# Moving two of the four per-turn weight-block sums of the SwiGLU down projection from the Vector engine to accumulating DMAs on the GpSimd queue

A Trainium2 kernel in raw Bass, reviewed for correctness before it was run.

## The reference

~~~python
import math
import jax, jax.numpy as jnp
from jax import lax
import numpy as np
D_MODEL = 2048
BATCH = 1
SEQ = 512
DEPTH = 1
N_MIXERS = 2
NSA_HEADS = 16
NSA_GROUPS = 4
NSA_HEAD_DIM = 128
NSA_REP = NSA_HEADS // NSA_GROUPS
CMP_LEN = 32
CMP_STRIDE = 16
SEL_BLOCK = 64
N_SELECT = 16
WINDOW = 512
Q_BLOCK = 128
NSA_IN = NSA_HEADS * NSA_HEAD_DIM + 6 * NSA_GROUPS * NSA_HEAD_DIM + 3 * NSA_HEADS
ML_HEADS = 8
ML_V_DIM = D_MODEL // ML_HEADS
ML_QK_DIM = ML_V_DIM // 2
ML_CHUNK = 64
ML_IN = 2 * ML_HEADS * ML_QK_DIM + 2 * ML_HEADS * ML_V_DIM + 2 * ML_HEADS
D_FF = -(-8 * D_MODEL // (3 * 256)) * 256
EPS = 1e-6
NEG_INIT = -1e30
kernel_name = 'hybrid_nsa_mlstm_swiglu_trunk'
def rms_norm(x, g):
    x32 = x.astype(jnp.float32)
    y = x32 * lax.rsqrt(jnp.mean(x32 * x32, axis=-1, keepdims=True) + EPS)
    return (y * g.astype(jnp.float32)).astype(x.dtype)
def masked_softmax(s, mask):
    s = jnp.where(mask, s.astype(jnp.float32), -jnp.inf)
    m = jnp.max(s, axis=-1, keepdims=True)
    m = jnp.where(jnp.isfinite(m), m, 0.0)
    p = jnp.exp(s - m)
    return p / jnp.maximum(jnp.sum(p, axis=-1, keepdims=True), 1e-30)
def compress_kv(kv, pos, w1, b1, w2):
    B, S, G, dh = kv.shape
    n_cmp = (S - CMP_LEN) // CMP_STRIDE + 1
    idx = jnp.arange(n_cmp)[:, None] * CMP_STRIDE + jnp.arange(CMP_LEN)[None, :]
    blocks = kv[:, idx] + pos[None, None, :, None, :]
    blocks = jnp.transpose(blocks, (0, 1, 3, 2, 4)).reshape(B, n_cmp, G, CMP_LEN * dh)
    hdn = jax.nn.gelu(blocks @ w1 + b1)
    return hdn @ w2
def nsa_mixer(h, w_in, b_gate, q_g, k_g, cmp_pos, cmp_w1, cmp_b1, cmp_w2, w_out):
    B, S, _ = h.shape
    G, R, dh = NSA_GROUPS, NSA_REP, NSA_HEAD_DIM
    qd, kvd = NSA_HEADS * dh, G * dh
    proj = h @ w_in
    q = rms_norm(proj[..., :qd].reshape(B, S, G, R, dh), q_g)
    kv = proj[..., qd:qd + 6 * kvd].reshape(B, S, 6, G, dh)
    gates = jax.nn.sigmoid(proj[..., qd + 6 * kvd:] + b_gate).reshape(B, S, G, R, 3)
    k_cmp = rms_norm(compress_kv(kv[:, :, 0], cmp_pos[0], cmp_w1[0], cmp_b1[0], cmp_w2[0]), k_g[0])
    v_cmp = compress_kv(kv[:, :, 1], cmp_pos[1], cmp_w1[1], cmp_b1[1], cmp_w2[1])
    k_sel = rms_norm(kv[:, :, 2], k_g[1])
    v_sel = kv[:, :, 3]
    k_win = rms_norm(kv[:, :, 4], k_g[2])
    v_win = kv[:, :, 5]
    n_cmp = k_cmp.shape[1]
    n_sel = S // SEL_BLOCK
    k_top = min(N_SELECT, n_sel)
    cmp_start = jnp.arange(n_cmp) * CMP_STRIDE
    cmp_end = cmp_start + CMP_LEN - 1
    sel_start = jnp.arange(n_sel) * SEL_BLOCK
    overlap = ((cmp_start[:, None] < sel_start[None, :] + SEL_BLOCK)
               & (cmp_start[:, None] + CMP_LEN > sel_start[None, :])).astype(jnp.float32)
    ks_blk = jnp.transpose(k_sel.reshape(B, n_sel, SEL_BLOCK, G, dh), (0, 3, 1, 2, 4))
    vs_blk = jnp.transpose(v_sel.reshape(B, n_sel, SEL_BLOCK, G, dh), (0, 3, 1, 2, 4))
    kw_pad = jnp.pad(k_win, ((0, 0), (WINDOW, 0), (0, 0), (0, 0)))
    vw_pad = jnp.pad(v_win, ((0, 0), (WINDOW, 0), (0, 0), (0, 0)))
    scale = dh ** -0.5
    bi = jnp.arange(B)[:, None, None, None]
    gi = jnp.arange(G)[None, :, None, None]
    jj = jnp.arange(n_sel)
    def block(qb):
        s0 = qb * Q_BLOCK
        t = s0 + jnp.arange(Q_BLOCK)
        qx = lax.dynamic_slice_in_dim(q, s0, Q_BLOCK, axis=1)
        gx = lax.dynamic_slice_in_dim(gates, s0, Q_BLOCK, axis=1)
        s = jnp.einsum('bqgrd,bcgd->bgrqc', qx, k_cmp) * scale
        p_cmp = masked_softmax(s, cmp_end[None, :] <= t[:, None])
        o_cmp = jnp.einsum('bgrqc,bcgd->bqgrd', p_cmp.astype(v_cmp.dtype), v_cmp)
        imp = jnp.einsum('bgrqc,cj->bgqj', p_cmp, overlap)
        cur = t // SEL_BLOCK
        valid = jj[None, :] <= cur[:, None]
        forced = (jj[None, :] == 0) | (jj[None, :] == cur[:, None]) | (jj[None, :] == cur[:, None] - 1)
        score = jnp.where(valid, jnp.where(forced, jnp.inf, imp), -jnp.inf)
        top_val, top_idx = lax.top_k(score, k_top)
        blk_ok = top_val > -jnp.inf
        kg = ks_blk[bi, gi, top_idx]
        vg = vs_blk[bi, gi, top_idx]
        s = jnp.einsum('bqgrd,bgqknd->bgrqkn', qx, kg) * scale
        key_pos = top_idx[..., None] * SEL_BLOCK + jnp.arange(SEL_BLOCK)
        smask = blk_ok[..., None] & (key_pos <= t[None, None, :, None, None])
        nk = k_top * SEL_BLOCK
        p = masked_softmax(s.reshape(B, G, R, Q_BLOCK, nk), smask.reshape(B, G, 1, Q_BLOCK, nk))
        o_sel = jnp.einsum('bgrqm,bgqmd->bqgrd', p.astype(vg.dtype), vg.reshape(B, G, Q_BLOCK, nk, dh))
        kw = lax.dynamic_slice_in_dim(kw_pad, s0, WINDOW + Q_BLOCK, axis=1)
        vw = lax.dynamic_slice_in_dim(vw_pad, s0, WINDOW + Q_BLOCK, axis=1)
        pos = s0 - WINDOW + jnp.arange(WINDOW + Q_BLOCK)
        wmask = (pos[None, :] >= 0) & (pos[None, :] <= t[:, None]) & (t[:, None] - pos[None, :] < WINDOW)
        s = jnp.einsum('bqgrd,bkgd->bgrqk', qx, kw) * scale
        p = masked_softmax(s, wmask)
        o_win = jnp.einsum('bgrqk,bkgd->bqgrd', p.astype(vw.dtype), vw)
        return gx[..., 0:1] * o_cmp + gx[..., 1:2] * o_sel + gx[..., 2:3] * o_win
    out = lax.map(block, jnp.arange(S // Q_BLOCK))
    out = jnp.moveaxis(out, 0, 1).reshape(B, S, NSA_HEADS * dh)
    return out @ w_out
def mlstm_mixer(h, w_in, b_if, out_g, w_out):
    B, S, _ = h.shape
    H, dk, dv, L = ML_HEADS, ML_QK_DIM, ML_V_DIM, ML_CHUNK
    nc = S // L
    proj = (h @ w_in).astype(jnp.float32)
    cuts = [H * dk, 2 * H * dk, 2 * H * dk + H * dv, 2 * H * dk + 2 * H * dv, 2 * H * dk + 2 * H * dv + H]
    q, k, v, o, ig, fg = jnp.split(proj, cuts, axis=-1)
    b_if = b_if.astype(jnp.float32)
    ig = ig + b_if[:H]
    lf = jax.nn.log_sigmoid(fg + b_if[H:])
    def chunks(a, d):
        return jnp.transpose(a.reshape(B, nc, L, H, d), (1, 0, 3, 2, 4))
    qc = chunks(q, dk)
    kc = chunks(k * dk ** -0.5, dk)
    vc = chunks(v, dv)
    igc = jnp.transpose(ig.reshape(B, nc, L, H), (1, 0, 3, 2))
    lfc = jnp.transpose(lf.reshape(B, nc, L, H), (1, 0, 3, 2))
    tril = jnp.tril(jnp.ones((L, L), dtype=bool))
    def step(carry, xs):
        C, n, m = carry
        qx, kx, vx, ix, fx = xs
        b = jnp.cumsum(fx, axis=-1)
        D = jnp.where(tril, b[..., :, None] - b[..., None, :] + ix[..., None, :], -jnp.inf)
        m_inter = b + m[..., None]
        m_t = jnp.maximum(m_inter, jnp.max(D, axis=-1))
        A = jnp.exp(D - m_t[..., None]) * jnp.einsum('bhtd,bhsd->bhts', qx, kx)
        dec = jnp.exp(m_inter - m_t)
        num = jnp.einsum('bhts,bhsv->bhtv', A, vx) + dec[..., None] * jnp.einsum('bhtd,bhdv->bhtv', qx, C)
        den = jnp.sum(A, axis=-1) + dec * jnp.einsum('bhtd,bhd->bht', qx, n)
        hx = num / jnp.maximum(jnp.abs(den), jnp.exp(-m_t))[..., None]
        b_last = b[..., -1]
        g = b_last[..., None] - b + ix
        m_new = jnp.maximum(b_last + m, jnp.max(g, axis=-1))
        w = jnp.exp(g - m_new[..., None])
        cd = jnp.exp(b_last + m - m_new)
        C = cd[..., None, None] * C + jnp.einsum('bhs,bhsd,bhsv->bhdv', w, kx, vx)
        n = cd[..., None] * n + jnp.einsum('bhs,bhsd->bhd', w, kx)
        return (C, n, m_new), hx
    init = (jnp.zeros((B, H, dk, dv), jnp.float32), jnp.zeros((B, H, dk), jnp.float32),
            jnp.full((B, H), NEG_INIT, jnp.float32))
    _, hs = lax.scan(step, init, (qc, kc, vc, igc, lfc))
    hs = jnp.transpose(hs, (1, 0, 3, 2, 4)).reshape(B, S, H, dv)
    hs = rms_norm(hs, out_g.reshape(H, dv)).reshape(B, S, H * dv)
    y = jax.nn.sigmoid(o) * hs
    return y.astype(h.dtype) @ w_out
def swiglu(h, wg, wu, wd):
    return (jax.nn.silu(h @ wg) * (h @ wu)) @ wd
def setup_inputs(seed: int = 0) -> dict:
    key = jax.random.key(seed)
    ks = jax.random.split(key, 24)
    n_nsa = sum(1 for i in range(DEPTH) if i % N_MIXERS == 0)
    n_ml = sum(1 for i in range(DEPTH) if i % N_MIXERS == 1)
    dh = NSA_HEAD_DIM
    f32 = jnp.float32
    def nrm(k, shape, scale):
        return jax.random.normal(k, shape, f32) * scale
    f_bias = jnp.linspace(3.0, 6.0, ML_HEADS, dtype=f32)
    b_if = jnp.concatenate([nrm(ks[14], (n_ml, ML_HEADS), 0.1),
                            f_bias[None, :] + nrm(ks[15], (n_ml, ML_HEADS), 0.1)], axis=-1)
    return {
        'x': nrm(ks[0], (BATCH, SEQ, D_MODEL), 1.0),
        'norm_mix_g': 1.0 + nrm(ks[1], (DEPTH, D_MODEL), 0.02),
        'norm_ffn_g': 1.0 + nrm(ks[2], (DEPTH, D_MODEL), 0.02),
        'nsa_w_in': nrm(ks[3], (n_nsa, D_MODEL, NSA_IN), D_MODEL ** -0.5),
        'nsa_b_gate': nrm(ks[4], (n_nsa, 3 * NSA_HEADS), 0.1),
        'nsa_q_norm_g': 1.0 + nrm(ks[5], (n_nsa, dh), 0.02),
        'nsa_k_norm_g': 1.0 + nrm(ks[6], (n_nsa, 3, dh), 0.02),
        'nsa_cmp_pos': nrm(ks[7], (n_nsa, 2, CMP_LEN, dh), 0.1),
        'nsa_cmp_w1': nrm(ks[8], (n_nsa, 2, CMP_LEN * dh, dh), (CMP_LEN * dh) ** -0.5),
        'nsa_cmp_b1': nrm(ks[9], (n_nsa, 2, dh), 0.02),
        'nsa_cmp_w2': nrm(ks[10], (n_nsa, 2, dh, dh), dh ** -0.5),
        'nsa_w_out': nrm(ks[11], (n_nsa, NSA_HEADS * dh, D_MODEL), (NSA_HEADS * dh) ** -0.5),
        'ml_w_in': nrm(ks[12], (n_ml, D_MODEL, ML_IN), D_MODEL ** -0.5),
        'ml_b_if': b_if,
        'ml_out_norm_g': 1.0 + nrm(ks[13], (n_ml, ML_HEADS * ML_V_DIM), 0.02),
        'ml_w_out': nrm(ks[16], (n_ml, ML_HEADS * ML_V_DIM, D_MODEL), (ML_HEADS * ML_V_DIM) ** -0.5),
        'ffn_w_gate': nrm(ks[17], (DEPTH, D_MODEL, D_FF), D_MODEL ** -0.5),
        'ffn_w_up': nrm(ks[18], (DEPTH, D_MODEL, D_FF), D_MODEL ** -0.5),
        'ffn_w_down': nrm(ks[19], (DEPTH, D_FF, D_MODEL), D_FF ** -0.5),
    }
def reference(x, norm_mix_g, norm_ffn_g, nsa_w_in, nsa_b_gate, nsa_q_norm_g, nsa_k_norm_g,
              nsa_cmp_pos, nsa_cmp_w1, nsa_cmp_b1, nsa_cmp_w2, nsa_w_out,
              ml_w_in, ml_b_if, ml_out_norm_g, ml_w_out,
              ffn_w_gate, ffn_w_up, ffn_w_down):
    for i in range(DEPTH):
        j = i // N_MIXERS
        h = rms_norm(x, norm_mix_g[i])
        if i % N_MIXERS == 0:
            x = x + nsa_mixer(h, nsa_w_in[j], nsa_b_gate[j], nsa_q_norm_g[j], nsa_k_norm_g[j],
                              nsa_cmp_pos[j], nsa_cmp_w1[j], nsa_cmp_b1[j], nsa_cmp_w2[j], nsa_w_out[j])
        else:
            x = x + mlstm_mixer(h, ml_w_in[j], ml_b_if[j], ml_out_norm_g[j], ml_w_out[j])
        h = rms_norm(x, norm_ffn_g[i])
        x = x + swiglu(h, ffn_w_gate[i], ffn_w_up[i], ffn_w_down[i])
    return x
_drawn_inputs = setup_inputs
def setup_inputs(seed=0):
    import zlib
    import numpy as np
    out = dict(_drawn_inputs(seed))
    spreads = {}
    factors = {'norm_mix_g': 8.0,
     'norm_ffn_g': 3.832,
     'nsa_b_gate': 7.011,
     'nsa_q_norm_g': 8.0,
     'nsa_k_norm_g': 8.0,
     'nsa_cmp_b1': 8.0}
    for name, (base, spread) in spreads.items():
        noise = np.random.default_rng([zlib.crc32(name.encode()), seed]).standard_normal(out[name].shape)
        drawn = base * np.exp(spread * noise) if base else spread * noise
        out[name] = __import__('jax').numpy.asarray(drawn.astype(out[name].dtype))
    for name, factor in factors.items():
        out[name] = (out[name] * factor).astype(out[name].dtype)
    return out
~~~

## The kernel before

This version passed the check below.

Parts that the change does not touch are left out, as marked.

~~~python
import concourse.bass as bass
from concourse import mybir
from contextlib import ExitStack
P = 128
S, D = 512, 2048
HEADS, GROUPS, DH = 16, 4, 128
REP = HEADS // GROUPS
CMP_LEN, CMP_STRIDE = 32, 16
N_CMP = (S - CMP_LEN) // CMP_STRIDE + 1
CPAD = 32
SEL_BLOCK, N_SELECT, WINDOW = 64, 16, 512
D_FF = 5632
EPS = 1e-6
MASKED = -2.0 ** 100
FLOOR = -2.0 ** 66
TT = S // P
KD = D // P
QCOL = 0
KVCOL = [HEADS * DH + n * GROUPS * DH for n in range(6)]
GATECOL = HEADS * DH + 6 * GROUPS * DH
NG = 3 * HEADS
UNIT = 1024
RAW, RING = 2, 4
CMP_UNITS = 13
P0, P_UNITS = 2 * CMP_UNITS, 16
A0 = P0 + GROUPS * P_UNITS
B0 = A0 + 24
F0 = B0 + 8
SLABS = D_FF // 512
G_UNITS, QUAD, DOWN = 16, 7, 14
TURN = G_UNITS + DOWN
UPS = [("g", j) for j in range(G_UNITS)]
MIXED = [("g", 0), ("g", 1), ("d", 0), ("d", 1)] \
    + [e for r in range(6) for e in (("g", 2 + r), ("d", 2 + 2 * r), ("d", 3 + 2 * r))] + UPS[8:]
DOWNS = [("d", j) for j in range(DOWN)]
PAIRS = (SLABS - 3) // 2
T3_DONE, T1_DONE, T2_DONE, T4_DONE = 1, 2, 3, 4
S1, S2, S3, N4, M0A, M1A, M1B = range(7)
LEFT = [M0A, M1A, S2, S1, S3, N4, M1B]
LAST = GROUPS - 1
OWN = LAST * REP
STEPS = REP * 2 * TT
HEAD_FILL = [0, 1, 2, 3]
FILL_P = [[4, 5, 6], [7], [], [8], [9], [], [10], [11], [12], [13], [14], [15], [], [], [16], [17],
          [18], [19], [20], [21], [22, 23], [], [24], [25], [26], [], [27], [28], [], [], [29], [30]]
TAIL_P = [31]
FILL_A = [[4, 5], []] + [[h + 6 * c for h in half] for c in range(6) for half in ([6, 7], [8, 9], [10, 11], [])] \
    + [[42], [43], [], [], [44], [45]]
TAIL_A, END_A = [46], 47
V_AT, K_AT, Q_AT = (next(i for i, f in enumerate(FILL_P) if u in f) for u in (7, 15, 23))
KSUM_AT, KB_AT, KB2_AT, QSUM_AT, KSPLIT_AT = 13, 17, 19, 26, STEPS - 2
assert S // SEL_BLOCK <= N_SELECT and WINDOW >= S
assert sum(FILL_P, HEAD_FILL) + TAIL_P == list(range(2 * P_UNITS)) and len(FILL_P) == STEPS
assert sum(FILL_A, HEAD_FILL) + TAIL_A + [END_A] == list(range(48)) and len(FILL_A) == STEPS
def nsa_swiglu_block(nc, x, mix_g, ffn_g, w_in, b_gate, q_g, k_g, cmp_pos, cmp_w1, cmp_b1, cmp_w2,
                     w_out, w_gate, w_up, w_down, out):
    f32, f32r, bf16 = mybir.dt.float32, mybir.dt.float32r, mybir.dt.bfloat16
    ACT, ALU, AX = mybir.ActivationFunctionType, mybir.AluOpType, mybir.AxisListType
    NC4 = N_CMP * GROUPS
    ctx = ExitStack()
    with ctx:
        def sb(name, shape, dt=f32):
            return ctx.enter_context(nc.sbuf_tensor(name, shape, dt))
        def over(name, shape, at, dt=f32):
            return nc.alloc_sbuf_tensor_at(name, shape, dt, offset=at)
        def sem(name):
            return ctx.enter_context(nc.semaphore(name))
# ... lines 68 to 77 left out
        CB = [P, CMP_STRIDE, S // CMP_STRIDE + 2, GROUPS]
# ... lines 79 to 81 left out
        opsh, opsl = over("opsh", [P, 2, QUAD, 256], q_at, f32r), over("opsl", [P, 2, QUAD, 256], q_at + 14 * 1024, f32r)
        t3 = over("t3", [P, UNIT], q_at + 28 * 1024)
        down = over("down", [P, 4, UNIT], q_at + 40 * 1024)
        stage_at = nc.sbuf_base
        kst, vst = sb("kst", [P, 2, S]), sb("vst", [P, 2, S])
# ... lines 87 to 89 left out
        PT_AT = [0, 3, 6, 4]
# ... lines 91 to 121 left out
        ps = ctx.enter_context(nc.psum_tensor("ps", [P, 8, S], f32))
# ... lines 123 to 128 left out
        raw_loaded = [sem(f"raw_loaded{i}") for i in range(RAW)]
        hi_ready, lo_ready, units_used = sem("hi_ready"), sem("lo_ready"), sem("units_used")
        zeroed, consts_ready, ident16_ready = sem("zeroed"), sem("consts_ready"), sem("ident16_ready")
        vector_done = sem("vector_done")
# ... lines 133 to 137 left out
        c_hi, c_lo, hb_ready, gelu_done = sem("c_hi"), sem("c_lo"), sem("hb_ready"), sem("gelu_done")
        kc_done, kc_sq, kc_raw, kcsum_done, kc_den = (sem(n) for n in ("kc_done", "kc_sq", "kc_raw", "kcsum_done", "kc_den"))
        kc_root, kc_diag, kcb_done, kc_norm = sem("kc_root"), sem("kc_diag"), sem("kcb_done"), sem("kc_norm")
        kc_hi, kc_lo, vc_done, vc_hi, vc_ready = (sem(n) for n in ("kc_hi", "kc_lo", "vc_done", "vc_hi", "vc_ready"))
        vst_ready, ksq_ready, kst_ready, ksum_done = sem("vst_ready"), sem("ksq_ready"), sem("kst_ready"), sem("ksum_done")
        k_den, k_root, kdiag_ready, kb_done, k_norm = (sem(n) for n in ("k_den", "k_root", "kdiag_ready", "kb_done", "k_norm"))
        q_hi, q_lo, qsq_ready, qsum_done = sem("q_hi"), sem("q_lo"), sem("qsq_ready"), sem("qsum_done")
        q_den, rqn_ready, k_hi, k_lo, v_hi, v_lo = (sem(n) for n in ("q_den", "rqn_ready", "k_hi", "k_lo", "v_hi", "v_lo"))
        group_ready, cs_done, cs_ready, c_exp, pc_ready = (sem(n) for n in ("group_ready", "cs_done", "cs_ready", "c_exp", "pc_ready"))
        trc_done, ptc_hi, ptc_ready = sem("trc_done"), sem("ptc_hi"), sem("ptc_ready")
        s_done, nb_ready, exp_done, p_ready = sem("s_done"), sem("nb_ready"), sem("exp_done"), sem("p_ready")
        tr_done, pt_hi, pt_lo, pv_done, o_ready = (sem(n) for n in ("tr_done", "pt_hi", "pt_lo", "pv_done", "o_ready"))
        ot_hi, ot_lo, own_hi, own_lo = sem("ot_hi"), sem("ot_lo"), sem("own_hi"), sem("own_lo")
        x2a_added, x2b_added, x2_sq = sem("x2a_added"), sem("x2b_added"), sem("x2_sq")
        h2_ready, h2T_banks, h2T_hi, h2T_lo = sem("h2_ready"), sem("h2T_banks"), sem("h2T_hi"), sem("h2T_lo")
        r2_den, r2_root, r2_diag, rb_done = sem("r2_den"), sem("r2_root"), sem("r2_diag"), sem("rb_done")
        gs_ready, silu_done, m_ready, m_hi, m_lo = (sem(n) for n in ("gs_ready", "silu_done", "m_ready", "m_hi", "m_lo"))
        down_loaded = [sem(f"down_loaded{i}") for i in range(4)]
        sums_ready, m_sums = sem("sums_ready"), sem("m_sums")
        y_added, stored = sem("y_added"), sem("stored")
        w_in_v = w_in[0].rearrange("(q k p) c -> q p k c", k=4, p=P)
        w_in_8 = w_in[0].rearrange("(q k p) c -> q p k c", k=8, p=P)
        w_gate_v = w_gate[0].rearrange("(q k p) c -> q p k c", k=4, p=P)
        w_up_v = w_up[0].rearrange("(q k p) c -> q p k c", k=4, p=P)
        w1_v = cmp_w1[0].rearrange("t (j l p) c -> t j p l c", l=8, p=P)
        w_out_v = w_out[0].rearrange("(q k p) c -> q p k c", k=4, p=P)
        w_down_v = w_down[0].rearrange("(s b c p) n -> c p s b n", b=2, c=2, p=P)
        def wait(eng, s, base, per=0, i=0):
            eng.wait_ge(s, i * per + base if per else base)
        def ended(halves):
            return [w // 2 for w in halves if w % 2]
        class Own:
            def __init__(self, eng):
                self.eng, self.base, self.local, self.per, self.i = eng, 0, 0, 0, 0
            def done(self, ins):
                ins.then_inc(vector_done, 1)
                self.local += 1
# ... lines 175 to 183 left out
        H_BANKS = [0, 1, 2, 3, 4, 5, 6, 7, 2, 3, 4, 5, 6, 7, 2, 3]
        def proj_bank(p, part):
            return 2 if isinstance(p, int) and p == 0 and part % 2 == 0 else 6
        def pt_tiles(i, pt):
            t, bk = i % TT, bank(4 + i % 2)
# ... lines 189 to 194 left out
        def operands_at(order, j):
            if order is DOWNS or order is UPS or j == G_UNITS - 1:
                return ("g", j)
            return ("d", DOWN - 1)
        block = ctx.enter_context(nc.Block())
        @block.sync
        def _(sp):
            def unit(n, halves, per=0, i=0):
                if n >= RAW:
                    wait(sp, lo_ready, n - RAW + 1, per, i)
                for dst, src in halves:
                    sp.dma_start(dst, src).then_inc(raw_loaded[n % RAW], 16)
            def k_halves(n, src, k):
                dst = raw[:, n % RAW, :].rearrange("p (k c) -> p k c", k=k)
                return [(dst[:, a:a + k // 2, :], src[:, a:a + k // 2, :]) for a in (0, k // 2)]
            def column_halves(n, src_a, src_b):
                dst = raw[:, n % RAW, :].rearrange("p (k c) -> p k c", k=4)
                return [(dst[:, :, 0:P], src_a), (dst[:, :, P:2 * P], src_b)]
            def group_units(first, per, g, g1):
                for b, (ca, cb) in enumerate(((KVCOL[3], KVCOL[5]), (KVCOL[2], KVCOL[4]))):
# ... lines 215 to 223 left out
            for t in range(TT):
                sp.dma_start(x_rows[:, t, :], x[0, t * P:(t + 1) * P, :]).then_inc(x_loaded[t], 16)
                if t == 0:
                    sp.dma_start(gain_row[:, :], mix_g.to_broadcast([P, D])).then_inc(gain_loaded, 16)
            for ty in range(2):
                n = ty * CMP_UNITS
# ... lines 230 to 234 left out
                unit(n, k_halves(n, w_in_8[ty][:, :, GATECOL + NG - P:GATECOL + NG], 8))
                for j in range(4):
                    unit(n + 1 + j, k_halves(n + 1 + j, w1_v[ty, j], 8))
            group_units(P0, 0, 0, 0)
            with sp.Fori(0, LAST) as g:
                group_units(P0 + P_UNITS, P_UNITS, g, g + 1)
            for c in range(8):
                for q in range(3):
                    n = A0 + 3 * c + q
                    unit(n, k_halves(n, w_out_v[q][:, :, c * 256:(c + 1) * 256], 4))
            for c in range(8):
                unit(B0 + c, k_halves(B0 + c, w_out_v[3][:, :, c * 256:(c + 1) * 256], 4))
            def up_unit(n, s, i, j):
                b, q, w = j // 8, j % 8 // 2, (w_gate_v, w_up_v)[j % 2]
                src = w[q][:, :, bass.ds(i * 1024 + s * 512 + b * 256, 256)]
                for dst, half in k_halves(n, src, 4):
                    sp.dma_start(dst, half).then_inc(raw_loaded[n % RAW], 16)
            def down_block(r, s, i, quad):
                c, col = r // 2, quad * 1024 + r % 2 * 512
                for b in range(2):
                    src = w_down_v[c][:, bass.ds(i * 2 + s, 1), b, col:col + 512].rearrange("p s n -> p (s n)")
                    sp.dma_start(down[:, r, b * 512:(b + 1) * 512], src).then_inc(down_loaded[r], 16)
            def ffn_loads(order, n0, s, i):
                for p, (kind, j) in enumerate(order):
                    if kind == "g":
                        if s < SLABS - 1 or j + RAW < G_UNITS:
                            wait(sp, lo_ready, n0 + p + 1, 2 * TURN, i)
                            up_unit(F0 + j, s + (j + RAW) // G_UNITS, i, (j + RAW) % G_UNITS)
                        if ("d", 0) not in order and j == 12:
                            sp.wait_ge(rb_done, 1)
                            for r in (0, 2, 1, 3):
                                down_block(r, 0, 0, 0)
                        continue
                    quad, o = j // QUAD, j % QUAD
                    if o in (2, 3, 5, 6) and (s < SLABS or quad == 0):
                        wait(sp, lo_ready, n0 + p + 1, 2 * TURN, i)
                        down_block({2: 0, 3: 1, 5: 3, 6: 2}[o], s - 1 + quad, i, 1 - quad)
            for j in range(RAW):
                sp.wait_ge(lo_ready, F0 + j - RAW + 1)
                up_unit(F0 + j, 0, 0, j)
            ffn_loads(UPS, F0, 0, 0)
            with sp.Fori(0, PAIRS) as i:
                for h in range(2):
                    ffn_loads(MIXED, F0 + G_UNITS + h * TURN, 1 + h, i)
            for s in (SLABS - 2, SLABS - 1):
                ffn_loads(MIXED, F0 + G_UNITS + (s - 1) * TURN, s, 0)
            ffn_loads(DOWNS, F0 + G_UNITS + (SLABS - 1) * TURN, SLABS, 0)
            out_v = out[0].rearrange("(t p) d -> p t d", p=P)
            for quad in range(2):
                for done, row, half in ((2, 0, 0), (5, 2, 1), (6, 0, 1), (7, 2, 0)):
                    at = (slice(None), slice(row, row + 2), slice(quad * 1024 + half * 512, quad * 1024 + half * 512 + 512))
                    sp.wait_ge(y_added, (SLABS - 1) * DOWN + quad * QUAD + done)
                    sp.dma_start(out_v[at], x2[at]).then_inc(stored, 16)
            sp.wait_ge(stored, 128)
        @block.gpsimd
        def _(pool):
            pool.dma_start(rows[0:64, :], cmp_pos[0].rearrange("t l d -> (t l) d")).then_inc(rows_loaded, 16)
            pool.dma_start(rows[64:66, :], cmp_b1[0]).then_inc(rows_loaded, 16)
            pool.dma_start(rows[66:67, :], q_g).then_inc(rows_loaded, 16)
            pool.dma_start(rows[67:70, :], k_g[0]).then_inc(rows_loaded, 16)
            pool.memset(ident[:, :], 0.0).then_inc(zeroed, 1)
            pool.memset(causal[:, :], 0.0).then_inc(zeroed, 1)
            pool.memset(causal_cmp[:, :, :], 0.0).then_inc(zeroed, 1)
            pool.memset(inv128[:, :], 1.0 / P).then_inc(zeroed, 1)
            pool.memset(neg_half[:, :], -0.5).then_inc(zeroed, 1)
            pool.memset(kch[:, :, :].bitcast(f32), 0.0).then_inc(zeroed, 1)
            pool.memset(kcl[:, :, :].bitcast(f32), 0.0).then_inc(zeroed, 1)
            pool.memset(hdn3[:, :, :, N_CMP:], 0.0).then_inc(zeroed, 1)
            pool.wait_ge(zeroed, 8)
            pool.affine_select(out=ident[:, :], in_=ident[:, :], compare_op=ALU.not_equal, fill=1.0, base=0,
                               pattern=[[-1, P]], channel_multiplier=1).then_inc(consts_ready, 1)
            pool.affine_select(out=causal[:, :], in_=causal[:, :], compare_op=ALU.is_ge, fill=MASKED, base=0,
                               pattern=[[-1, P]], channel_multiplier=1).then_inc(consts_ready, 1)
            pool.affine_select(out=causal_cmp[:, :, :], in_=causal_cmp[:, :, :], compare_op=ALU.is_ge,
                               fill=MASKED, base=-(CMP_LEN - 1), pattern=[[P, TT], [-CMP_STRIDE, CPAD]],
                               channel_multiplier=1).then_inc(consts_ready, 1)
            pool.dma_start(bgate[:, :], b_gate.to_broadcast([P, NG])).then_inc(bgate_loaded, 16)
            pool.dma_start(w2[:, :, :], cmp_w2[0].rearrange("t p d -> p t d")).then_inc(w2_loaded, 16)
            def inverse_root(ap, done):
                n, m = ap.shape
                pool.tensor_tensor(ap, ap, neg_half[0:n, 0:1].to_broadcast([n, m]), ALU.pow).then_inc(done, 1)
            for t in range(TT):
                pool.wait_ge(rms_den, t + 1)
                inverse_root(rr[:, t:t + 1], rms_root)
            pool.wait_ge(kc_den, 1)
            inverse_root(krr[0:NC4, 0:1], kc_root)
            def group_roots(p):
                wait(pool, k_den, 1, 1, p)
                inverse_root(krr[:, :], k_root)
                for b in range(2):
                    wait(pool, q_den, b + 1, 2, p)
                    inverse_root(rqn[:, b * 2 * TT:(b + 1) * 2 * TT], rqn_ready)
            group_roots(0)
            with pool.Fori(0, LAST) as g:
                group_roots(g + 1)
            for t in range(TT):
                if t < OWN // TT:
                    pool.wait_ge(ot_lo, 2 * t + 2)
                pool.dma_start(x2[:, t, :], x[0, t * P:(t + 1) * P, :]).then_inc(x2_loaded, 16)
            pool.dma_start(gain_row[:, :], ffn_g.to_broadcast([P, D])).then_inc(gain2_loaded, 16)
            pool.wait_ge(r2_den, 1)
            inverse_root(rr[:, :], r2_root)
        @block.scalar
        def _(act):
            def copy(dst, src):
                return nc.scalar.activation(dst, src, ACT.Copy)
            def square(dst, src):
                return nc.scalar.activation(dst, src, ACT.Square)
            def split(n, per=0, i=0):
                wait(act, raw_loaded[n % RAW], 32 * (n // RAW + 1), 32 * per // RAW, i)
                if n >= RING:
                    wait(act, units_used, n - RING + 1, per, i)
                copy(wh[:, n % RING, :], raw[:, n % RAW, :]).then_inc(hi_ready, 1)
            def sum_squares(t):
                act.wait_ge(x_loaded[t], 16)
                if t >= 2:
                    act.wait_ge(ss_done, t - 1)
                nc.scalar.activation(x_sq[:, t % 2, :], x_rows[:, t, :], ACT.Square,
                                     accum_out=ss[:, t:t + 1]).then_inc(ss_done, 1)
            def hidden_columns(t):
                for q in range(4):
# ... lines 356 to 370 left out
            for ty in range(2):
                for j in range(CMP_UNITS):
# ... lines 373 to 389 left out
                    if j == CMP_UNITS - 1:
                        act.wait_ge(hb_ready, ty + 1)
                        src = bank(4)[:, GROUPS:GROUPS + NC4]
                        if ty == 0:
                            dsts = [hdn[:, :, :].rearrange("p c g -> p (c g)")]
                        else:
                            src = src.rearrange("p (c g) -> p g c", g=GROUPS)
                            dsts = [hdn3[:, :, r, 0:N_CMP] for r in range(3)]
                        for dst in dsts:
                            last = nc.scalar.activation(dst, src, ACT.Gelu_apprx_tanh, bias=hb[:, ty:ty + 1])
                        last.then_inc(gelu_done, 1)
            def values_out(per, i, p):
# ... lines 402 to 408 left out
            def queries_out(per, i, p, h0):
                wait(act, units_used, P0 + 12 + 2 * h0, per, i)
                if h0 == 0:
                    wait(act, kb_done, 2, 2, p)
                else:
                    wait(act, qsum_done, 1, 2, p)
                for h in (h0, h0 + 1):
# ... lines 416 to 444 left out
            def attention(g, fill, tail, last):
# ... lines 446 to 455 left out
                def pt_part(i):
                    wait(act, tr_done, i + 1, STEPS, g)
                    if i >= TT and i % TT == 0:
                        wait(act, pv_done, i // TT, 2 * REP, g)
                    for dst, src in pt_tiles(i, pth):
                        last = copy(dst, src)
                    last.then_inc(pt_hi, 1)
                def head_out(h):
                    wait(act, pv_done, 2 * (h + 1), 2 * REP, g)
                    if last:
                        copy(hTh[:, OWN + h, :], bank(1)).then_inc(own_hi, 1)
                    else:
                        copy(ot[:, bass.ds(g * REP + h, 1), :].rearrange("p a b -> p (a b)"), bank(1))\
                            .then_inc(o_ready, 1)
                def first_out(q):
                    copy(hTh[:, 2 * q:2 * q + 2, :], ot[:, 2 * q:2 * q + 2, :]).then_inc(ot_hi, 1)
                def after(j):
                    ends = () if last else (V_AT, K_AT, Q_AT)
                    return ([] if j in ends else ended(fill[j])) + (ended(fill[j - 1]) if j - 1 in ends else [])
                def splits(units):
                    for u in units:
                        if last:
                            split(A0 + u + RING)
                        else:
                            split(P0 + P_UNITS + u + RING, P_UNITS, g)
                if last:
# ... lines 482 to 514 left out
                head_out(REP - 1)
                splits(ended(tail + [END_A] if last else tail))
                if not last:
                    values_split(g + 1)
# ... lines 519 to 525 left out
            for c in range(4):
# ... lines 527 to 529 left out
                split(B0 + 2 * c + 1 + RING)
                for t in range(TT):
                    act.wait_ge(x2b_added, 4 * c + 4)
                    if c or t:
                        act.wait_ge(x2_sq, 4 * c + t)
                    nc.scalar.activation(pbuf[:, 0, :], x2[:, t, c * 512:(c + 1) * 512], ACT.Square,
                                         accum_out=ss[:, 4 * c + t:4 * c + t + 1]).then_inc(x2_sq, 1)
            def up_split(n, s, i, j):
                r = F0 + s * G_UNITS + j
                wait(act, raw_loaded[r % RAW], 32 * (r // RAW + 1), 64 * G_UNITS // RAW, i)
                wait(act, units_used, n - RING + 1, 2 * TURN, i)
                copy(wh[:, n % RING, :], raw[:, r % RAW, :]).then_inc(hi_ready, 1)
            def down_split(n, s, i, j):
                turn, o = 2 * (s - 1) + j // QUAD, j % QUAD
                if o in (0, 1, 5):
                    r = (0, 2, 0, 0, 0, 3)[o]
                    wait(act, down_loaded[r], 32 * (turn + 1), 128, i)
                    src = down[:, r, :]
                else:
                    src, done = {2: (down[:, 0, :], T2_DONE), 3: (down[:, 1, :], T1_DONE), 4: (t3[:, :], T3_DONE),
                                 6: (down[:, 2, :], T4_DONE)}[o]
                    wait(act, sums_ready, 4 * turn + done, 16, i)
                wait(act, units_used, n - RING + 1, 2 * TURN, i)
                copy(wh[:, n % RING, :], src).then_inc(hi_ready, 1)
            def slab(order, after, n0, s, i):
                ahead = [(s, e) for e in order] + [(s + 1, e) for e in after]
                for p, (kind, j) in enumerate(order):
                    if s == 0 and j == 1:
                        hidden_part(3)
                    if kind == "g" and j in (6, 14):
                        wait(act, gs_ready, 2 * s + j // 8 + 1, 4, i)
                        nc.scalar.activation(ffn_work[:, 0:2, :], ffn_work[:, 0:2, :], ACT.Silu).then_inc(silu_done, 1)
                    for b in range(2):
                        if (kind, j) == operands_at(order, 8 * b + 7):
                            wait(act, m_ready, 2 * s + b + 1, 4, i)
                            wait(act, units_used, n0 + p + 1, 2 * TURN, i)
                            copy(opsh[:, b, M0A, :], ffn_work[:, 2, 0:256]).then_inc(m_hi, 1)
                            copy(opsh[:, b, M1A:M1B + 1, :].rearrange("p o c -> p (o c)"), ffn_work[:, 3, :]).then_inc(m_hi, 1)
                            wait(act, m_sums, 2 * s + b + 1, 4, i)
                            copy(opsh[:, b, S1:N4 + 1, :].rearrange("p o c -> p (o c)"),
                                 ffn_work[:, 0:2, :].rearrange("p a c -> p (a c)")).then_inc(m_hi, 1)
                    if p + RING < len(ahead):
                        turn, (what, unit) = ahead[p + RING]
                        (up_split if what == "g" else down_split)(n0 + p + RING, turn, i, unit)
            slab(UPS, MIXED[:RING], F0, 0, 0)
            with act.Fori(0, PAIRS) as i:
                for h in range(2):
                    slab(MIXED, MIXED[:RING], F0 + G_UNITS + h * TURN, 1 + h, i)
            slab(MIXED, MIXED[:RING], F0 + G_UNITS + (SLABS - 3) * TURN, SLABS - 2, 0)
            slab(MIXED, DOWNS[:RING], F0 + G_UNITS + (SLABS - 2) * TURN, SLABS - 1, 0)
            slab(DOWNS, [], F0 + G_UNITS + (SLABS - 1) * TURN, SLABS, 0)
        @block.vector
        def _(dve):
            own = Own(dve)
            def lo(dst, src, hi, done):
                nc.vector.tensor_tensor(dst, src, hi.bitcast(f32), ALU.subtract).then_inc(done, 1)
            def split(n, per=0, i=0):
                wait(dve, hi_ready, n + 1, per, i)
                lo(wl[:, n % RING, :], raw[:, n % RAW, :], wh[:, n % RING, :], lo_ready)
            dve.wait_ge(consts_ready, 1)
            nc.vector.tensor_copy(ident16[:, :], ident[:, :]).then_inc(ident16_ready, 1)
            def norm(t):
                dve.wait_ge(ss_done, t + 1)
                nc.vector.tensor_scalar(rr[:, t:t + 1], ss[:, t:t + 1], 1.0 / D, EPS, ALU.mult, ALU.add)\
                    .then_inc(rms_den, 1)
                if t == 0:
# ... lines 596 to 616 left out
            for ty in range(2):
                for j in range(CMP_UNITS):
# ... lines 619 to 643 left out
                    if n == CMP_UNITS + 2:
                        dve.wait_ge(kcsum_done, 1)
                        nc.vector.tensor_scalar(krr[0:NC4, 0:1], bank(7)[0:NC4, 0:1], EPS, P ** -2.0, ALU.add, ALU.mult)\
                            .then_inc(kc_den, 1)
                    if n == CMP_UNITS + 4:
# ... lines 649 to 660 left out
                    if j == CMP_UNITS - 1:
# ... lines 662 to 665 left out
                        nc.vector.tensor_tensor(hb[:, ty:ty + 1], bank(4)[:, S // 4:S // 4 + 1], hb[:, ty:ty + 1],
                                                ALU.add).then_inc(hb_ready, 1)
            def keys_out(p):
                for b in range(2):
# ... lines 670 to 701 left out
            for u in range(P_UNITS):
# ... lines 703 to 722 left out
                if u == 2:
                    dve.wait_ge(gates_done, 1)
                    dve.wait_ge(bgate_loaded, 16)
                    nc.vector.tensor_tensor(gates[:, :, :], bank(4).rearrange("p (t c) -> p t c", t=TT)[:, :, P - NG:P],
                                            bgate[:, :].rearrange("p (a c) -> p a c", a=1).to_broadcast([P, TT, NG]),
                                            ALU.add).then_inc(gate_arg, 1)
                if u == 3:
                    dve.wait_ge(gate_exp, 1)
# ... lines 731 to 738 left out
            def attention(g, fill, tail, last):
# ... lines 740 to 754 left out
                def splits(units):
                    for u in units:
                        if last and u % 3 == 2:
# ... lines 758 to 760 left out
                            for b in range(2):
                                at = x2[:, 2 * b:2 * b + 2, u // 3 * 256:(u // 3 + 1) * 256]
                                nc.vector.tensor_tensor(at, at, bank(6 + b).rearrange("p (t c) -> p t c", t=2),
                                                        ALU.add).then_inc(x2a_added, 1)
                        if last:
                            split(A0 + u + RING)
# ... lines 767 to 884 left out
                if last:
                    dve.wait_ge(own_hi, REP)
                    lo(hTl[:, OWN + REP - 1, :], bank(1), hTh[:, OWN + REP - 1, :], own_lo)
                else:
                    queries_out(g + 1, 2)
                splits(ended(tail + [END_A] if last else tail))
            with dve.Fori(0, LAST) as g:
                own.enter(g, DVE_GROUP)
# ... lines 893 to 899 left out
            for c in range(4):
                for half in range(2):
                    u = 2 * c + half
                    dve.wait_ge(units_used, B0 + u + 1)
                    for b in range(2):
                        at = x2[:, 2 * b:2 * b + 2, u * 256:(u + 1) * 256]
                        nc.vector.tensor_tensor(at, at, bank(4 + 2 * half + b).rearrange("p (t c) -> p t c", t=2),
                                                ALU.add).then_inc(x2b_added, 1)
                    if half == 0:
                        split(B0 + u + RING)
# ... lines 910 to 920 left out
            dve.wait_ge(x2_sq, 16)
            own.done(nc.vector.reduce_sum(rr[:, :], ss[:, :].rearrange("p (c t) -> p t c", t=TT), axis=AX.X))
            own.settle()
            own.done(nc.vector.tensor_scalar(rr[:, :], rr[:, :], 1.0 / D, EPS, ALU.mult, ALU.add))
            own.settle()
            nc.vector.tensor_scalar(rr[:, :], rr[:, :], P ** -2.0, None, ALU.mult).then_inc(r2_den, 1)
            dve.wait_ge(r2_root, 1)
            for t in range(TT):
                last = nc.vector.tensor_scalar(diag[:, t, :], ident[:, :], rr[:, t:t + 1], None, ALU.mult)
            last.then_inc(r2_diag, 1)
            def up_split(n, s, i, j):
                wait(dve, hi_ready, n + 1, 2 * TURN, i)
                lo(wl[:, n % RING, :], raw[:, (F0 + s * G_UNITS + j) % RAW, :], wh[:, n % RING, :], lo_ready)
            def add(out_, a, b):
                nc.vector.tensor_tensor(out_, a, b, ALU.add).then_inc(sums_ready, 1)
            def down_split(n, s, i, j):
                turn, o = 2 * (s - 1) + j // QUAD, j % QUAD
                if o == 2:
                    wait(dve, sums_ready, 4 * turn + T1_DONE, 16, i)
                    add(down[:, 0, :], down[:, 1, :], down[:, 3, :])
                    wait(dve, sums_ready, 4 * turn + T2_DONE, 16, i)
                    add(down[:, 2, :], down[:, 0, :], down[:, 2, :])
                src = (down[:, 0, :], down[:, 2, :], down[:, 0, :], down[:, 1, :], t3[:, :], down[:, 3, :], down[:, 2, :])[o]
                wait(dve, hi_ready, n + 1, 2 * TURN, i)
                lo(wl[:, n % RING, :], src, wh[:, n % RING, :], lo_ready)
                if o == 1:
                    wait(dve, down_loaded[1], 32 * (turn + 1), 128, i)
                    wait(dve, down_loaded[3], 32 * (turn + 1), 128, i)
                    add(t3[:, :], down[:, 1, :], down[:, 3, :])
                    add(down[:, 1, :], down[:, 0, :], down[:, 1, :])
            def down_out(n, s, i, j):
                quad, o = j // QUAD, j % QUAD
                before = 14 * (s - 1) + QUAD * quad
                row, half, op, after = ((0, 0, ALU.add, 0), (0, 0, ALU.add, 1), (0, 1, ALU.subtract, 0), (2, 1, ALU.add, 0),
                                        (2, 1, ALU.subtract, 4), (0, 1, ALU.add, 3), (2, 0, ALU.add, 0))[o]
                at = x2[:, row:row + 2, quad * 1024 + half * 512:quad * 1024 + half * 512 + 512]
                wait(dve, units_used, n + 1, 2 * TURN, i)
                if after:
                    wait(dve, y_added, before + after, 2 * DOWN, i)
                nc.vector.tensor_tensor(at, at, ps[:, down_bank(j):down_bank(j) + 2, :], op).then_inc(y_added, 1)
            def slab(order, after, n0, s, i):
                ahead = [(s, e) for e in order] + [(s + 1, e) for e in after]
                both = rbc[:, :].rearrange("p (a c) -> p a c", a=1).to_broadcast([P, 2, S])
                for p, (kind, j) in enumerate(order):
                    n, b = n0 + p, j // 8
                    if kind == "d":
                        down_out(n, s, i, j)
                    if s == 0 and j == 1:
# ... lines 969 to 973 left out
                    if kind == "g" and j in (6, 14):
                        wait(dve, units_used, n + 1, 2 * TURN, i)
                        nc.vector.tensor_tensor(ffn_work[:, 0:2, :], ps[:, 4 * b:4 * b + 2, :], both, ALU.mult)\
                            .then_inc(gs_ready, 1)
                    if kind == "g" and j in (7, 15):
                        wait(dve, units_used, n + 1, 2 * TURN, i)
                        own.done(nc.vector.tensor_tensor(ffn_work[:, 2:4, :], ps[:, 4 * b + 2:4 * b + 4, :], both, ALU.mult))
                        own.settle()
# ... lines 982 to 989 left out
                    for b in range(2):
                        if (kind, j) == operands_at(order, 8 * b + 7):
# ... lines 992 to 1000 left out
                            own.settle()
                            nc.vector.tensor_tensor(n4, m1a, s2, ALU.add).then_inc(m_sums, 1)
                            wait(dve, m_hi, 6 * s + 3 * b + 3, 12, i)
                            lo(opsl[:, b, S1:N4 + 1, :].rearrange("p o c -> p (o c)"),
                               ffn_work[:, 0:2, :].rearrange("p a c -> p (a c)"),
                               opsh[:, b, S1:N4 + 1, :].rearrange("p o c -> p (o c)"), m_lo)
                    if p + RING < len(ahead):
                        turn, (what, unit) = ahead[p + RING]
                        (up_split if what == "g" else down_split)(n + RING, turn, i, unit)
            slab(UPS, MIXED[:RING], F0, 0, 0)
            with dve.Fori(0, PAIRS) as i:
                own.enter(i, 12)
                for h in range(2):
                    slab(MIXED, MIXED[:RING], F0 + G_UNITS + h * TURN, 1 + h, i)
                own.leave(PAIRS)
            slab(MIXED, MIXED[:RING], F0 + G_UNITS + (SLABS - 3) * TURN, SLABS - 2, 0)
            slab(MIXED, DOWNS[:RING], F0 + G_UNITS + (SLABS - 2) * TURN, SLABS - 1, 0)
            slab(DOWNS, [], F0 + G_UNITS + (SLABS - 1) * TURN, SLABS, 0)
        @block.tensor
        def _(pe):
# ... lines 1021 to 1026 left out
            def arrive(n, per=0, i=0):
                wait(pe, lo_ready, n + 1, per, i)
            def columns_half(n, q, half, bk):
                for kk in range(4):
# ... lines 1031 to 1354 left out
            def slab(order, n0, s, i):
                for p, (kind, j) in enumerate(order):
                    n = n0 + p
                    wait(pe, lo_ready, n + 1, 2 * TURN, i)
                    if kind == "d":
                        if j < 3:
# ... lines 1361 to 1387 left out
DVE_GROUP = 4 + 5 + 4 + 3 * STEPS
_INS = ['x', 'norm_mix_g', 'norm_ffn_g', 'nsa_w_in', 'nsa_b_gate', 'nsa_q_norm_g', 'nsa_k_norm_g', 'nsa_cmp_pos',
        'nsa_cmp_w1', 'nsa_cmp_b1', 'nsa_cmp_w2', 'nsa_w_out', 'ffn_w_gate', 'ffn_w_up', 'ffn_w_down']
_OUTS = [((1, 512, 2048), 'float32')]
def kernel(**inputs):
# ... lines 1393 to 1398 left out
    for name in _INS:
        a = _np.ascontiguousarray(inputs[name])
        arrays[f"in_{name}_dram"] = a
        args.append(nc.dram_tensor(f"in_{name}_dram", a.shape, _mybir.dt.from_np(a.dtype), kind="ExternalInput").ap())
    for i, (shape, dtype) in enumerate(_OUTS):
        dt = _mybir.dt.from_np(_np.dtype(dtype))
        args.append(nc.dram_tensor(f"out_{i}_dram", shape, dt, kind="ExternalOutput").ap())
# ... lines 1406 to 1410 left out
~~~

## The change

The down projection multiplies 2x2 blocks with seven products, so each turn needs four sums of `w_down` blocks: T1 = W11 + W12, T2 = T1 + W22, T3 = W12 + W22 and T4 = T2 + W21. The change takes T1 and T3 off the Vector engine. SP loads a second copy of W12 straight into `t3`, and GpSimd issues two accumulating DMAs per turn, which form T1 in `down[:, 1, :]` and T3 in `t3`. T2 and T4 stay on Vector, and new semaphores `t3_loaded`, `t1_summed` and `t3_summed` carry the hand-overs.

~~~diff
--- before.py
+++ after.py
@@ -33,11 +33,12 @@
 MIXED = [("g", 0), ("g", 1), ("d", 0), ("d", 1)] \
     + [e for r in range(6) for e in (("g", 2 + r), ("d", 2 + 2 * r), ("d", 3 + 2 * r))] + UPS[8:]
 DOWNS = [("d", j) for j in range(DOWN)]
 PAIRS = (SLABS - 3) // 2
-T3_DONE, T1_DONE, T2_DONE, T4_DONE = 1, 2, 3, 4
+T2_DONE, T4_DONE = 1, 2
 S1, S2, S3, N4, M0A, M1A, M1B = range(7)
 LEFT = [M0A, M1A, S2, S1, S3, N4, M1B]
+W12_COPY = 4
 LAST = GROUPS - 1
 OWN = LAST * REP
 STEPS = REP * 2 * TT
 HEAD_FILL = [0, 1, 2, 3]
@@ -152,8 +153,9 @@
         h2_ready, h2T_banks, h2T_hi, h2T_lo = sem("h2_ready"), sem("h2T_banks"), sem("h2T_hi"), sem("h2T_lo")
         r2_den, r2_root, r2_diag, rb_done = sem("r2_den"), sem("r2_root"), sem("r2_diag"), sem("rb_done")
         gs_ready, silu_done, m_ready, m_hi, m_lo = (sem(n) for n in ("gs_ready", "silu_done", "m_ready", "m_hi", "m_lo"))
         down_loaded = [sem(f"down_loaded{i}") for i in range(4)]
+        t3_loaded, t3_summed, t1_summed = sem("t3_loaded"), sem("t3_summed"), sem("t1_summed")
         sums_ready, m_sums = sem("sums_ready"), sem("m_sums")
         y_added, stored = sem("y_added"), sem("stored")
         w_in_v = w_in[0].rearrange("(q k p) c -> q p k c", k=4, p=P)
         w_in_8 = w_in[0].rearrange("(q k p) c -> q p k c", k=8, p=P)
@@ -249,27 +251,29 @@
                 src = w[q][:, :, bass.ds(i * 1024 + s * 512 + b * 256, 256)]
                 for dst, half in k_halves(n, src, 4):
                     sp.dma_start(dst, half).then_inc(raw_loaded[n % RAW], 16)
             def down_block(r, s, i, quad):
+                dst, done = (t3[:, :], t3_loaded) if r == W12_COPY else (down[:, r, :], down_loaded[r])
+                r = 1 if r == W12_COPY else r
                 c, col = r // 2, quad * 1024 + r % 2 * 512
                 for b in range(2):
                     src = w_down_v[c][:, bass.ds(i * 2 + s, 1), b, col:col + 512].rearrange("p s n -> p (s n)")
-                    sp.dma_start(down[:, r, b * 512:(b + 1) * 512], src).then_inc(down_loaded[r], 16)
+                    sp.dma_start(dst[:, b * 512:(b + 1) * 512], src).then_inc(done, 16)
             def ffn_loads(order, n0, s, i):
                 for p, (kind, j) in enumerate(order):
                     if kind == "g":
                         if s < SLABS - 1 or j + RAW < G_UNITS:
                             wait(sp, lo_ready, n0 + p + 1, 2 * TURN, i)
                             up_unit(F0 + j, s + (j + RAW) // G_UNITS, i, (j + RAW) % G_UNITS)
                         if ("d", 0) not in order and j == 12:
                             sp.wait_ge(rb_done, 1)
-                            for r in (0, 2, 1, 3):
+                            for r in (0, 1, 3, W12_COPY, 2):
                                 down_block(r, 0, 0, 0)
                         continue
                     quad, o = j // QUAD, j % QUAD
-                    if o in (2, 3, 5, 6) and (s < SLABS or quad == 0):
+                    if o >= 2 and (s < SLABS or quad == 0):
                         wait(sp, lo_ready, n0 + p + 1, 2 * TURN, i)
-                        down_block({2: 0, 3: 1, 5: 3, 6: 2}[o], s - 1 + quad, i, 1 - quad)
+                        down_block({2: 0, 3: 1, 4: W12_COPY, 5: 3, 6: 2}[o], s - 1 + quad, i, 1 - quad)
             for j in range(RAW):
                 sp.wait_ge(lo_ready, F0 + j - RAW + 1)
                 up_unit(F0 + j, 0, 0, j)
             ffn_loads(UPS, F0, 0, 0)
@@ -333,8 +337,15 @@
                 pool.dma_start(x2[:, t, :], x[0, t * P:(t + 1) * P, :]).then_inc(x2_loaded, 16)
             pool.dma_start(gain_row[:, :], ffn_g.to_broadcast([P, D])).then_inc(gain2_loaded, 16)
             pool.wait_ge(r2_den, 1)
             inverse_root(rr[:, :], r2_root)
+            for turn in range(2 * SLABS):
+                pool.wait_ge(down_loaded[0], 32 * (turn + 1))
+                pool.wait_ge(down_loaded[1], 32 * (turn + 1))
+                pool.dma_start(down[:, 1, :], down[:, 0, :], accum_op=ALU.add).then_inc(t1_summed, 16)
+                pool.wait_ge(down_loaded[3], 32 * (turn + 1))
+                pool.wait_ge(t3_loaded, 32 * (turn + 1))
+                pool.dma_start(t3[:, :], down[:, 3, :], accum_op=ALU.add).then_inc(t3_summed, 16)
         @block.scalar
         def _(act):
             def copy(dst, src):
                 return nc.scalar.activation(dst, src, ACT.Copy)
@@ -544,12 +555,14 @@
                 if o in (0, 1, 5):
                     r = (0, 2, 0, 0, 0, 3)[o]
                     wait(act, down_loaded[r], 32 * (turn + 1), 128, i)
                     src = down[:, r, :]
+                elif o in (3, 4):
+                    src, done = ((down[:, 1, :], t1_summed), (t3[:, :], t3_summed))[o - 3]
+                    wait(act, done, 16 * (turn + 1), 64, i)
                 else:
-                    src, done = {2: (down[:, 0, :], T2_DONE), 3: (down[:, 1, :], T1_DONE), 4: (t3[:, :], T3_DONE),
-                                 6: (down[:, 2, :], T4_DONE)}[o]
-                    wait(act, sums_ready, 4 * turn + done, 16, i)
+                    src, done = (down[:, 0, :], T2_DONE) if o == 2 else (down[:, 2, :], T4_DONE)
+                    wait(act, sums_ready, 2 * turn + done, 8, i)
                 wait(act, units_used, n - RING + 1, 2 * TURN, i)
                 copy(wh[:, n % RING, :], src).then_inc(hi_ready, 1)
             def slab(order, after, n0, s, i):
                 ahead = [(s, e) for e in order] + [(s + 1, e) for e in after]
@@ -935,20 +948,16 @@
                 nc.vector.tensor_tensor(out_, a, b, ALU.add).then_inc(sums_ready, 1)
             def down_split(n, s, i, j):
                 turn, o = 2 * (s - 1) + j // QUAD, j % QUAD
                 if o == 2:
-                    wait(dve, sums_ready, 4 * turn + T1_DONE, 16, i)
+                    wait(dve, lo_ready, n, 2 * TURN, i)
+                    wait(dve, t1_summed, 16 * (turn + 1), 64, i)
                     add(down[:, 0, :], down[:, 1, :], down[:, 3, :])
-                    wait(dve, sums_ready, 4 * turn + T2_DONE, 16, i)
+                    wait(dve, sums_ready, 2 * turn + T2_DONE, 8, i)
                     add(down[:, 2, :], down[:, 0, :], down[:, 2, :])
                 src = (down[:, 0, :], down[:, 2, :], down[:, 0, :], down[:, 1, :], t3[:, :], down[:, 3, :], down[:, 2, :])[o]
                 wait(dve, hi_ready, n + 1, 2 * TURN, i)
                 lo(wl[:, n % RING, :], src, wh[:, n % RING, :], lo_ready)
-                if o == 1:
-                    wait(dve, down_loaded[1], 32 * (turn + 1), 128, i)
-                    wait(dve, down_loaded[3], 32 * (turn + 1), 128, i)
-                    add(t3[:, :], down[:, 1, :], down[:, 3, :])
-                    add(down[:, 1, :], down[:, 0, :], down[:, 1, :])
             def down_out(n, s, i, j):
                 quad, o = j // QUAD, j % QUAD
                 before = 14 * (s - 1) + QUAD * quad
                 row, half, op, after = ((0, 0, ALU.add, 0), (0, 0, ALU.add, 1), (0, 1, ALU.subtract, 0), (2, 1, ALU.add, 0),
~~~

## The check

The check is the build for the chip, then a run in the instruction-level simulator with its race detector on. The run must end, and the outputs must be finite and agree with the reference within bounds. The ways it can end:

A. it passes
B. a data race: two accesses to the same memory (SBUF, PSUM or DRAM) that nothing orders, a PSUM bank conflict among them
C. a semaphore race: a wait that different increments can meet, or an increment or clear that is not ordered with a wait and can change what the wait sees
D. deadlock or hang: instructions wait on each other for ever, whether the build finds the cycle, the simulator stops, or the run times out
E. NaN or inf turns up in an output or on the way
F. wrong values: finite, but they differ from the reference by more than the check allows
G. a read of memory that was never written or still holds another tile's data, or an access out of bounds
H. the build refuses the kernel: no space, an operand or instruction that the hardware rules do not allow, or a check of the builder such as low-precision accumulation
I. the chip stops the program with an error

## The review, before the run

**Counts.** `SLABS` is 11. Each block gets one initial load plus 2·11−1 later ones, so 22 in all, and `for turn in range(2 * SLABS)` runs 22 turns. Each load is two DMAs of 16, which matches `32 * (turn + 1)`. Each accumulate adds 16, and a pair of slabs has four turns, so the step of 64 is right. `sums_ready` now rises by 2 per turn, so `2 * turn + done` with step 8 is right.

**T1 in `down[:, 1, :]`.** GpSimd waits for `down_loaded[0]` and `down_loaded[1]`. Readers wait for `t1_summed`: Vector at o == 2 and ACT at o == 3. The next load follows `lo_ready` of o == 3. Safe.

**T3 in `t3`.** GpSimd waits for `down_loaded[3]` and `t3_loaded`, and ACT waits for `t3_summed` at o == 4. The reload follows `lo_ready` of o == 4. The `down[3]` reload follows o == 5, after the accumulate has finished reading it. Safe.

**T2 overwriting `down[0]`.** The T1 DMA's read is closed by `t1_summed`. Vector's own earlier reads are closed by `wait(dve, lo_ready, n, ...)`, and ACT's by `hi_ready` at o == 0. T4 overwriting `down[2]` is covered the same way through o == 1.

**First write of `t3`.** It now comes from SP at j == 12 of slab 0, after `rb_done` and `lo_ready` of that unit. Attention's users of the overlaid region should be finished by then.

**Semaphore reuse.** Next-turn increments of `down_loaded[0]`, `down_loaded[1]`, `down_loaded[3]` and `t3_loaded` are issued only after the GpSimd waits have passed, through `t1_summed` or `t3_summed`. No wait can be met by a later turn.

**Deadlock.** Turn k's loads depend only on turn k−1's splits. GpSimd reaches its loop after `inverse_root(rr[:, :], r2_root)`, so `rb_done` is not held up.

**Build and numerics.** The DMAs are fp32 to fp32 with no cast, on the GpSimd queue. The Trainium skill's page "DMA: Bandwidth & Descriptors" allows accumulation there. T1 and T3 keep the same operands.

**Least trusted: the load of `down[3]` against T2.** Vector runs `add(down[:, 0, :], down[:, 1, :], down[:, 3, :])` at o == 2. The old code waited for `down_loaded[3]` at o == 1, before the T3 sum, and that wait also protected T2. The change deletes it.

What remains is `t1_summed >= 16 * (turn + 1)`. GpSimd issues that DMA after waiting only for blocks 0 and 1. Its wait for `down_loaded[3]` comes afterwards, so at turn k T1 carries knowledge of block 3 only up to turn k−1. In turn 0 it carries none.

The other inputs do not help. `hi_ready` brings ACT's waits on `down_loaded[0]` at o == 0 and `down_loaded[2]` at o == 1. ACT waits for `down_loaded[3]` only at o == 5, and for `t3_summed` only at o == 4, both after T2.

The one remaining link is queue order. SP issues block 3 before block 2, both in `(0, 1, 3, W12_COPY, 2)` and in steady state (o == 5 before o == 6), and ACT waits for block 2. The same skill page says completion is not FIFO per issuing engine, and that a later DMA's semaphore says nothing about an earlier one. The code itself does not lean on queue order elsewhere: GpSimd waits for blocks 0 and 1 separately.

In simulated time block 3 has very probably landed, so values should be right and NaN is unlikely. A detector that does not order DMAs of one queue will report the SP write of `down[:, 3, :]` against Vector's read. One that treats the queue as in-order will accept it. The repair is a Vector wait on `down_loaded[3]` of `32 * (turn + 1)` before T2.

Chances: A 31%, B 58%, C 3%, D 2%, E 1%, F 1%, G 2%, H 2%, I 0%.

Forecast: B

## The result

The version passed the check. It also gave the right result on a Trainium2 chip.

## An earlier try

An earlier version of this change failed with a data race:

~~~text
RaceCondition: Single-core race (core 0)
WRITE(down_56) without proper synchronization with prior op READ(down_56) which is DVE instruction #1292, but this WRITE is only synchronized with DVE instructions through #1291.
Prior Instruction I-5019 : DVE TensorTensor wait:S[hi_ready]>=R[DVE_tmp_5016] out=[dt.float32r@wl_set+2048:[[4096, 128], [1, 1024]]] in=[dt.float32@down_56_set:[[4096, 128], [1, 1024]], dt.float32@wh_set+2048:[[4096, 128], [1, 1024]]] op=AluOpType.subtract  update:S[lo_ready]++1
Current Instruction I-5038 : DVE TensorTensor wait:S[t1_summed]>=R[DVE_tmp_5035] out=[dt.float32@down_56_set:[[4096, 128], [1, 1024]]] in=[dt.float32@down_56_set+1024:[[4096, 128], [1, 1024]], dt.float32@down_56_set+3072:[[4096, 128], [1, 1024]]] op=AluOpType.add  update:S[sums_ready]++1
~~~

From that version to this one:

~~~diff
--- before.py
+++ after.py
@@ -332,27 +332,25 @@
             with pool.Fori(0, LAST) as g:
                 group_roots(g + 1)
             for t in range(TT):
                 if t < OWN // TT:
                     pool.wait_ge(ot_lo, 2 * t + 2)
                 pool.dma_start(x2[:, t, :], x[0, t * P:(t + 1) * P, :]).then_inc(x2_loaded, 16)
             pool.dma_start(gain_row[:, :], ffn_g.to_broadcast([P, D])).then_inc(gain2_loaded, 16)
             pool.wait_ge(r2_den, 1)
             inverse_root(rr[:, :], r2_root)
-            def block_sums(i):
-                wait(pool, down_loaded[0], 32, 32, i)
-                wait(pool, down_loaded[1], 32, 32, i)
+            for turn in range(2 * SLABS):
+                pool.wait_ge(down_loaded[0], 32 * (turn + 1))
+                pool.wait_ge(down_loaded[1], 32 * (turn + 1))
                 pool.dma_start(down[:, 1, :], down[:, 0, :], accum_op=ALU.add).then_inc(t1_summed, 16)
-                wait(pool, down_loaded[3], 32, 32, i)
-                wait(pool, t3_loaded, 32, 32, i)
+                pool.wait_ge(down_loaded[3], 32 * (turn + 1))
+                pool.wait_ge(t3_loaded, 32 * (turn + 1))
                 pool.dma_start(t3[:, :], down[:, 3, :], accum_op=ALU.add).then_inc(t3_summed, 16)
-            with pool.Fori(0, 2 * SLABS) as i:
-                block_sums(i)
         @block.scalar
         def _(act):
             def copy(dst, src):
                 return nc.scalar.activation(dst, src, ACT.Copy)
             def square(dst, src):
                 return nc.scalar.activation(dst, src, ACT.Square)
             def split(n, per=0, i=0):
                 wait(act, raw_loaded[n % RAW], 32 * (n // RAW + 1), 32 * per // RAW, i)
                 if n >= RING:
@@ -945,18 +943,19 @@
             last.then_inc(r2_diag, 1)
             def up_split(n, s, i, j):
                 wait(dve, hi_ready, n + 1, 2 * TURN, i)
                 lo(wl[:, n % RING, :], raw[:, (F0 + s * G_UNITS + j) % RAW, :], wh[:, n % RING, :], lo_ready)
             def add(out_, a, b):
                 nc.vector.tensor_tensor(out_, a, b, ALU.add).then_inc(sums_ready, 1)
             def down_split(n, s, i, j):
                 turn, o = 2 * (s - 1) + j // QUAD, j % QUAD
                 if o == 2:
+                    wait(dve, lo_ready, n, 2 * TURN, i)
                     wait(dve, t1_summed, 16 * (turn + 1), 64, i)
                     add(down[:, 0, :], down[:, 1, :], down[:, 3, :])
                     wait(dve, sums_ready, 2 * turn + T2_DONE, 8, i)
                     add(down[:, 2, :], down[:, 0, :], down[:, 2, :])
                 src = (down[:, 0, :], down[:, 2, :], down[:, 0, :], down[:, 1, :], t3[:, :], down[:, 3, :], down[:, 2, :])[o]
                 wait(dve, hi_ready, n + 1, 2 * TURN, i)
                 lo(wl[:, n % RING, :], src, wh[:, n % RING, :], lo_ready)
             def down_out(n, s, i, j):
                 quad, o = j // QUAD, j % QUAD
~~~

## Which parts matter

Each of these was run through the same check:

- the change without its part at lines 256 to 265 (from `sp.dma_start(down[:, r, b * 512:(b + 1) * 512], src).then_inc(down_loa`) of the kernel before: deadlocked ("DeadlockException: Deadlock detected! / simulate(): machine quiescent with 7 timeline(s) still parked — deadlock: /   core 0 I-11253: parked on SemWait { wait: SyncWait { sync_type: semaphore, id: 113, ant_name: Some("lo_ready"), wait_mode: sem_ge_reg, wait_value: None, wait_reg: Some("PE_tmp_11249") }, receive_overhead_ns: 12 }")

## Why

**Block 3 against T2.** T2, `add(down[:, 0, :], down[:, 1, :], down[:, 3, :])`, has no direct wait on `down_loaded[3]`. The old wait at o == 1 is gone, and `t1_summed` follows only from blocks 0 and 1. In every turn an order remains through block 2.

SP issues block 3 before block 2 every time. The first issue is `for r in (0, 1, 3, W12_COPY, 2)`. Later, `5: 3` comes before `6: 2`. At o == 1 ACT waits for `down_loaded[2]` at `32 * (turn + 1)`, then copies and raises `hi_ready`. Vector waits for that `hi_ready` in its own o == 1 split, which precedes T2 in its code.

The Trainium skill's page "DMA: Bandwidth & Descriptors" says that each engine's semaphore increment lands only after every earlier write from that engine. It also derives the engine count from the slowest dimensions of the two access patterns. Every `down_block` DMA has 128 partitions by 512 columns on both sides, so each uses all 16 engines. The full 32 of block 2 therefore covers block 3. The detector accepted this; the output does not show by which rule.

The order `(0, 2, 1, 3)` at the start would have removed this link for the first turn, though there the gate and up loads that SP issues after block 3, over the same 16 engines, are also waited for by ACT and split by Vector before T2. A block 2 DMA spread over fewer engines would have broken the link on the engines it left out. Neither was run alone.

**T2 over `down[:, 0, :]`.** The earlier try decides this place. Vector's o == 0 split reads that block, and T2 overwrites it. Before the change T1 was a Vector instruction after those reads, and the wait on its `sums_ready` covered them. With T1 a DMA, the wait on `t1_summed` says nothing about Vector's latest reads. The detector reported exactly that: the write was "only synchronized with DVE instructions through #1291".

The line `wait(dve, lo_ready, n, 2 * TURN, i)` closes it, because it requires all splits before unit n. It covers T4's overwrite of `down[:, 2, :]` after the o == 1 read as well. It cannot hang, since those splits stand earlier in Vector's own code. The same step also replaced the `Fori` in GpSimd by a Python loop; which effect that had alone is not run.

**The accumulating DMAs.** GpSimd waits for both operands before each DMA. Readers wait for `t1_summed` or `t3_summed` at 16 per turn, Vector's split of `t3` through ACT's `hi_ready`. Block 1 is reloaded after `lo_ready` of o == 3 and `t3` after o == 4, both behind ACT's waits on the sums. Block 3 is reloaded after o == 5, so the T3 DMA has finished reading it.

**Counts.** SP makes 1 + 21 loads per block, GpSimd runs 22 turns, and each load adds 32. `sums_ready` rises by 2 per turn, 8 per pair of slabs.

**The second W12 load.** With lines 256 to 265 left as before, `down_block` still writes `down[:, r, :]` and raises `down_loaded[r]`, and the first W12 copy is never asked for. `t3_loaded` then stays at zero. In code order GpSimd's wait on `t3_loaded` stands before the T3 DMA; ACT's wait on `t3_summed` at o == 4 stands before its copy; Vector's split needs that copy's `hi_ready`; PE needs the `lo_ready`. The printed deadlock, PE parked on `lo_ready`, fits. Only one of the seven parked timelines is printed, so the middle of the chain comes from the code. This run shows that the load is needed. It also put back the old issue order, but it ended in a deadlock and does not settle whether that order is safe.

## On a chip

The simulator pass leaves open whether DMA landing order on silicon protects T2's read of block 3. The skill page's account of ordered semaphore writes supports it when both DMAs use the same 16 engines, and the chip run gave the right result, though one right result does not by itself exclude a rare race.

## The review in hindsight

The review found the place that carries the most weight and followed the link through block 2, SP's issue order and ACT's wait. It then discounted that link with "a later DMA's semaphore says nothing about an earlier one". The page says this of a later DMA on one engine against an earlier one on sixteen. The review dropped that condition and assumed the two cases were alike without working out the engine counts.

The code shows the counts. `down_block` uses the same 128 by 512 shape for every block, so blocks 2 and 3 spread over the same 16 engines. The page's rule that an increment lands after every earlier write of its engine then orders them. Putting block 2 last in `(0, 1, 3, W12_COPY, 2)` puts block 3 before block 2 in the first turn too, as in the later ones.

The review's account of `wait(dve, lo_ready, n, ...)` was right, and the earlier try confirms it. The counts and the deadlock argument also held.

## What to carry to other kernels

When work moves from an engine to a DMA, list what waiting on the old instruction also ordered, above all the engine's own earlier reads of a buffer that it is about to overwrite. The earlier try raced on exactly that. Before calling a wait on a later DMA useless for an earlier one, compare the queue, issue order and engine count of the two: by the skill page an increment lands after earlier writes of the same engine, but for a DMA issued from SP or ACT only on the engines which the later DMA uses. The page's advice to authors is still a wait on the earlier DMA's own completion semaphore, and it says that sharing a queue or engine is not a substitute.
